# A change to a kernel

A Trainium2 kernel in Tile. Each change is traced through the code before it is run; then its result is given, and at the end why.

## The inputs

From the reference program:

~~~python
D_MODEL = 1024
BATCH = 1
SEQ = 256
DEPTH = 2
D_FF = 2816
RET_HEADS = 4
RET_QK_DIM = 128
RET_V_DIM = 128
RET_CHUNK = 128
MLA_HEADS = 8
MLA_NOPE = 64
MLA_ROPE = 32
MLA_V = 64
Q_LORA = 256
KV_LORA = 128
Q_BLOCK = 128
ROPE_THETA = 10000.0
EPS = 1e-6
RET_Q_W = RET_HEADS * RET_QK_DIM
RET_V_W = RET_HEADS * RET_V_DIM
IN_SPLITS = [RET_Q_W, RET_Q_W, RET_V_W, RET_V_W, Q_LORA, KV_LORA, MLA_ROPE]
IN_WIDTH = sum(IN_SPLITS)
IN_OFFSETS = list(np.cumsum(IN_SPLITS)[:-1])
MIX_WIDTH = RET_HEADS * RET_V_DIM + MLA_HEADS * MLA_V
kernel_name = "hybrid_retention_mla_macaron"
_drawn_inputs = setup_inputs
def setup_inputs(seed: int = 0) -> dict:
    key = jax.random.key(seed)
    ks = iter(jax.random.split(key, 32))
    L, D, F = DEPTH, D_MODEL, D_FF
    def w(shape, fan_in):
        return jax.random.normal(next(ks), shape, jnp.float32) * (fan_in ** -0.5)
    def gain(shape):
        return 1.0 + 0.02 * jax.random.normal(next(ks), shape, jnp.float32)
    x = jax.random.normal(next(ks), (BATCH, SEQ, D), jnp.float32)
    positions = jnp.broadcast_to(jnp.arange(SEQ, dtype=jnp.int32)[None], (BATCH, SEQ))
    return {
        "x": x,
        "positions": positions,
        "ffn1_norm": gain((L, D)),
        "ffn1_w_gate": w((L, D, F), D),
        "ffn1_w_up": w((L, D, F), D),
        "ffn1_w_down": w((L, F, D), F),
        "mix_norm": gain((L, D)),
        "w_in": w((L, D, IN_WIDTH), D),
        "ret_head_norm": gain((L, RET_HEADS, RET_V_DIM)),
        "q_lat_norm": gain((L, Q_LORA)),
        "w_uq": w((L, Q_LORA, MLA_HEADS * (MLA_NOPE + MLA_ROPE)), Q_LORA),
        "kv_lat_norm": gain((L, KV_LORA)),
        "w_ukv": w((L, KV_LORA, MLA_HEADS * (MLA_NOPE + MLA_V)), KV_LORA),
        "qn_nope": gain((L, MLA_NOPE)),
        "qn_rope": gain((L, MLA_ROPE)),
        "kn_nope": gain((L, MLA_NOPE)),
        "kn_rope": gain((L, MLA_ROPE)),
        "w_o": w((L, MIX_WIDTH, D), MIX_WIDTH),
        "ffn2_norm": gain((L, D)),
        "ffn2_w_gate": w((L, D, F), D),
        "ffn2_w_up": w((L, D, F), D),
        "ffn2_w_down": w((L, F, D), F),
    }
def setup_inputs(seed=0):
    import zlib
    import numpy as np
    out = dict(_drawn_inputs(seed))
    spreads = {}
    factors = {'ffn1_norm': 3.624,
     'ret_head_norm': 5.019,
     'q_lat_norm': 8.0,
     'kv_lat_norm': 8.0,
     'qn_nope': 8.0,
     'qn_rope': 8.0,
     'kn_nope': 8.0,
     'kn_rope': 8.0,
     'ffn2_norm': 5.107}
    for name, (base, spread) in spreads.items():
        noise = np.random.default_rng([zlib.crc32(name.encode()), seed]).standard_normal(out[name].shape)
        drawn = base * np.exp(spread * noise) if base else spread * noise
        out[name] = __import__('jax').numpy.asarray(drawn.astype(out[name].dtype))
    for name, factor in factors.items():
        out[name] = (out[name] * factor).astype(out[name].dtype)
    return out
~~~

## The kernel

This version passes the check below.

~~~python
import math
from contextlib import ExitStack
import numpy as np
import concourse.bacc as _bacc
import concourse.bass as bass
import concourse.tile as tile
from concourse import mybir
from concourse._compat import with_exitstack
from concourse.bass_utils import run_bass_kernel_spmd
from concourse.masks import make_identity
F32 = mybir.dt.float32
F32R = mybir.dt.float32r
I32 = mybir.dt.int32
AF = mybir.ActivationFunctionType
ALU = mybir.AluOpType
AX = mybir.AxisListType
P = 128
L = 2
D = 1024
KD = 8
S = 256
NT = 2
F = 2816
NF = 22
RH = 4
MH = 8
NOPE = 64
ROPE = 32
QK = NOPE + ROPE
EPS = 1e-6
SCALE = float(np.float32(QK) ** np.float32(-0.5))
NIF = 80
UW = 1024
RQ_SPLIT = [(0, 1, 2, 3), (4,), (5, 6, 7)]
RG_SPLIT = [(0, 1, 2, 3, 4), (5, 6, 7)]
C_MASK = 0
C_DEC = C_MASK + 384
C_INV = C_DEC + RH * 384
C_N3 = C_INV + NIF
C_N24 = C_N3 + 6
CW = C_N24 + 24
G_F1, G_MIX, G_F2, G_QL, G_KL, G_RH, G_QN, G_KN = 0, 8, 16, 24, 26, 27, 31, 32
GC = 33
GR = GC + 2 * ROPE
FFN_WIDTHS = [UW] * (2 * NF + NF)
WIDTHS = (FFN_WIDTHS + [2 * 416] * 4 + [UW] * 4 + [768] * 2 + [UW] + [UW] * 12 + [UW] * 8 + FFN_WIDTHS) * L
W_LAYER = sum(WIDTHS) // L
DN_ORDER = ([(d, k) for d in range(2) for k in range(NF - 2)] + [(d, k) for d in range(2) for k in (NF - 2, NF - 1)]
            + [(d, k) for d in range(2, KD) for k in range(NF)])
WO_ORDER = [(0, 0), (1, 0), (2, 0), (0, 1), (1, 1), (2, 1), (3, 0), (3, 1)]
def _short(v, bits):
    m, e = math.frexp(v)
    return math.ldexp(round(math.ldexp(m, bits)), e - bits)
@with_exitstack
def body(ctx: ExitStack, tc, xT_d, pos_d, cst_d, gn_d, w_d, out_d):
    nc = tc.nc
    const = ctx.enter_context(tc.tile_pool(name="const", bufs=1))
    wp = ctx.enter_context(tc.tile_pool(name="wp", bufs=3))
    xp = ctx.enter_context(tc.tile_pool(name="xp", bufs=1))
    hp = ctx.enter_context(tc.tile_pool(name="hp", bufs=1))
    tp = ctx.enter_context(tc.tile_pool(name="tp", bufs=2))
    ap = ctx.enter_context(tc.tile_pool(name="ap", bufs=1))
    sp = ctx.enter_context(tc.tile_pool(name="sp", bufs=2))
    mm2 = ctx.enter_context(tc.tile_pool(name="mm2", bufs=2, space=bass.MemoryType.PSUM))
    aux = ctx.enter_context(tc.tile_pool(name="aux", bufs=2, space=bass.MemoryType.PSUM))
    def ps2(name):
        return mm2.tile([P, 2, 512], F32, tag="mm2", name=name)
    def psS(name):
        return aux.tile([P, 512], F32, tag="sS", name=name)
    def ps1(name):
        return aux.tile([P, 512], F32, tag="aux", name=name)
    mm = nc.tensor.matmul
    tt = nc.vector.tensor_tensor
    stt = nc.vector.scalar_tensor_tensor
    ts = nc.vector.tensor_scalar
    act = nc.scalar.activation
    def split(h, lo, x, gain=None):
        if gain is None:
            act(out=h, in_=x, func=AF.Copy)
            tt(out=lo, in0=x, in1=h.bitcast(F32), op=ALU.subtract)
        else:
            act(out=h, in_=x, func=AF.Copy, scale=gain)
            stt(out=lo, in0=x, scalar=gain, in1=h.bitcast(F32), op0=ALU.mult, op1=ALU.subtract)
    units = []
    emitted = []
    off = [0]
    def add_unit(ncols, pieces=1, gains=None):
        units.append((off[0], ncols, pieces, gains))
        off[0] += ncols
        return len(units) - 1
    def emit_unit():
        o, n, pieces, gains = units[len(emitted)]
        i = len(emitted)
        assert n == WIDTHS[i]
        src = w_d[o * P:(o + n) * P].rearrange("(p c) -> p c", p=P)
        raw = wp.tile([P, UW], F32, tag="raw", name=f"raw{i}", bufs=4)
        hi = wp.tile([P, UW], F32R, tag="whi", name=f"whi{i}", bufs=7)
        lo = wp.tile([P, UW], F32R, tag="wlo", name=f"wlo{i}", bufs=7)
        step = n // pieces
        dstep = step if i < 4 else n
        for c in range(0, n, dstep):
            nc.sync.dma_start(out=raw[:, c:c + dstep], in_=src[:, c:c + dstep])
            if i == 0 and c == 0:
                nc.sync.dma_start(out=gn, in_=gn_d)
            if i < 2:
                xs = slice(UW * i + c, UW * i + c + dstep)
                nc.sync.dma_start(out=xt[:, xs], in_=xT_d[:, xs])
        segs = gains or [(c, step, None) for c in range(0, n, step)]
        for c, w, g in segs:
            split(hi[:, c:c + w], lo[:, c:c + w], raw[:, c:c + w], g)
        emitted.append((hi, lo))
    def get(i, ahead=2):
        while len(emitted) <= min(i + ahead, len(units) - 1):
            emit_unit()
        return emitted[i]
    xt = xp.tile([P, KD * S], F32, tag="x", name="x")
    x = [xt[:, d * S:(d + 1) * S] for d in range(KD)]
    gn = const.tile([P, L, GR], F32, name="gn")
    cst = const.tile([P, CW], F32, name="cst")
    posi = const.tile([P, NT], I32, name="posi")
    ident = const.tile([P, P], F32, name="ident")
    ones = const.tile([P, P], F32, name="ones")
    mhalf = const.tile([P, 8], F32, name="mhalf")
    plan = []
    for l in range(L):
        e = {}
        def ffn_units(first):
            gu = [add_unit(UW, 2 if first and f < 4 else 1) for f in range(2 * NF)]
            dn = [add_unit(UW) for _ in range(22)]
            return gu, dn
        e["f1"] = ffn_units(l == 0)
        e["ckq"] = [add_unit(2 * 416) for _ in range(4)]
        e["rq"] = [add_unit(UW) for _ in range(4)]
        gcol = lambda c: gn[:, l, c:c + 1]
        e["uq"] = [add_unit(768, 1, [(0, 768, gcol(G_QL + j))]) for j in range(2)]
        e["ukv"] = add_unit(1024, 1, [(0, 1024, gcol(G_KL))])
        for r in ("rg", "rk", "rv"):
            e[r] = [add_unit(UW) for _ in range(4)]
        hg = [(256 * j, 256, gcol(G_RH + j)) for j in range(RH)]
        e["wo"] = [add_unit(UW, 1, hg if half else None) for _, half in WO_ORDER]
        e["f2"] = ffn_units(False)
        plan.append(e)
    class Norm:
        pass
    def prep(d, st, gcol):
        xhl = hp.tile([P, 2, S], F32R, tag=f"xhl{d}", name=f"xhl{d}")
        split(xhl[:, 0], xhl[:, 1], x[d], gcol)
        st.xhl.append(xhl)
    def prep_sq(d, st, pool=False):
        sq = tp.tile([P, S], F32, tag="sq", name="sq", bufs=3)
        if pool:
            nc.gpsimd.tensor_tensor(out=sq, in0=x[d], in1=x[d], op=ALU.mult)
        else:
            act(out=sq, in_=x[d], func=AF.Square)
        if d == 0:
            st.acc = sq
        else:
            acc = tp.tile([P, S], F32, tag="acc", name="acc")
            (nc.gpsimd.tensor_tensor if pool else tt)(out=acc, in0=st.acc, in1=sq, op=ALU.add)
            st.acc = acc
    def new_norm():
        st = Norm()
        st.xhl = []
        return st
    def rsqrt(dst, src, k):
        if k <= 8:
            nc.gpsimd.tensor_tensor(out=dst, in0=src, in1=mhalf[:, :k], op=ALU.pow)
            return
        ts(out=dst.bitcast(I32), in0=src.bitcast(I32), scalar1=-0.5, scalar2=float(0x5F3759DF), op0=ALU.mult, op1=ALU.add)
        a = sp.tile([P, 48], F32, tag="nwa", name="nwa", bufs=1)[:, :k]
        b = sp.tile([P, 48], F32, tag="nwb", name="nwb", bufs=1)[:, :k]
        for _ in range(3):
            tt(out=a, in0=dst, in1=dst, op=ALU.mult)
            stt(out=b, in0=a, scalar=-0.5, in1=src, op0=ALU.mult, op1=ALU.mult)
            last = stt(out=dst, in0=b, scalar=1.5, in1=dst, op0=ALU.add, op1=ALU.mult)
        return last
    def rstd_of(st):
        ps = ps1("ss")
        for t in range(NT):
            tok = slice(t * P, (t + 1) * P)
            mm(out=ps[:, t:t + 1], lhsT=st.acc[:, tok], rhs=ones[:, 0:1], start=True, stop=True)
        ms = sp.tile([P, NT], F32, tag="ms", name="ms")
        ts(out=ms, in0=ps[:, :NT], scalar1=1.0 / D, scalar2=EPS, op0=ALU.mult, op1=ALU.add)
        st.ms = ms
    def rstd_rows(st):
        st.rstd = sp.tile([P, NT], F32, tag="rstd", name="rstd")
        rsqrt(st.rstd, st.ms, NT)
        st.dg = sp.tile([P, NT, P], F32, tag="dg", name="dg", bufs=1)
        for t in range(NT):
            ts(out=st.dg[:, t], in0=ident, scalar1=st.rstd[:, t:t + 1], scalar2=None, op0=ALU.mult)
    def rstd_bc(st):
        pb = ps1("rb")
        mm(out=pb[:, :S], lhsT=ones, rhs=st.dg.rearrange("p t c -> p (t c)"), start=True, stop=True)
        st.rbc = sp.tile([P, S], F32, tag="rbc", name="rbc", bufs=1)
        act(out=st.rbc, in_=pb[:, :S], func=AF.Copy)
    def block(ps, hi, lo, xhl, k, last):
        if k == 0:
            mm(out=ps, lhsT=hi, rhs=xhl.rearrange("p a s -> p (a s)"), start=True, stop=False)
            mm(out=ps[:, :S], lhsT=lo, rhs=xhl[:, 0], start=False, stop=False)
        else:
            mm(out=ps[:, :S], lhsT=lo, rhs=xhl[:, 0], start=False, stop=False)
            return mm(out=ps, lhsT=hi, rhs=xhl.rearrange("p a s -> p (a s)"), start=False, stop=last)
    def residual(d, ps, alpha):
        x1 = tp.tile([P, S], F32, tag="x1", name="x1")
        if alpha == 1.0:
            tt(out=x1, in0=ps[:, :S], in1=x[d], op=ALU.add)
            tt(out=x[d], in0=ps[:, S:], in1=x1, op=ALU.add)
        else:
            stt(out=x1, in0=ps[:, :S], scalar=alpha, in1=x[d], op0=ALU.mult, op1=ALU.add)
            stt(out=x[d], in0=ps[:, S:], scalar=alpha, in1=x1, op0=ALU.mult, op1=ALU.add)
    def ffn(st, gu, dn, nxt, gnext, first=False):
        h = []
        pgu = {}
        def gu_mm(f, ks=range(KD)):
            if f not in pgu:
                pgu[f] = ps2(f"gu{f}")
            ps = pgu[f]
            for k in ks:
                hi, lo = get(gu[2 * f + k // 4])
                for j in range(2):
                    c = slice((k % 4 * 2 + j) * P, (k % 4 * 2 + j + 1) * P)
                    m = block(ps[:, j], hi[:, c], lo[:, c], st.xhl[k], k, k == KD - 1)
            return m
        held = {}
        def gu_sum(f):
            ps = pgu.pop(f)
            a = tp.tile([P, 2, S], F32, tag="ga", name="ga")
            act(out=a, in_=ps[:, :, :S], func=AF.Copy)
            t = tp.tile([P, 2, S], F32, tag="gt", name="gt")
            tt(out=t, in0=ps[:, :, S:], in1=a, op=ALU.add)
            held[f] = t
        def gu_evict(f):
            if f not in held:
                gu_sum(f)
            t = held.pop(f)
            tt(out=t, in0=t, in1=st.rbc.unsqueeze(1).broadcast_to([P, 2, S]), op=ALU.mult)
            s = tp.tile([P, S], F32, tag="gs", name="gs")
            act(out=s, in_=t[:, 0], func=AF.Silu)
            hf = tp.tile([P, S], F32, tag="gh", name="gh")
            tt(out=hf, in0=s, in1=t[:, 1], op=ALU.mult)
            if f % 2 == 0:
                h.append(hp.tile([P, 2, 2, S], F32R, tag=f"h{f // 2}", name=f"h{f}"))
            hh = h[f // 2]
            split(hh[:, f % 2, 0], hh[:, f % 2, 1], hf)
        gu_mm(0)
        if first:
            m = gu_mm(1, range(6))
            with tc.issue_after(m.ins):
                rstd_of(st)
            rstd_rows(st)
            gu_mm(1, range(6, KD))
            gu_sum(0)
            m = gu_mm(2, range(3))
            with tc.issue_after(m.ins):
                rstd_bc(st)
            gu_evict(0)
            gu_evict(1)
            gu_mm(2, range(3, KD))
            gu_evict(2)
        else:
            rstd_of(st)
            rstd_rows(st)
            gu_mm(1, range(2))
            rstd_bc(st)
            gu_evict(0)
            gu_mm(1, range(2, KD))
            gu_evict(1)
        for f in range(3 if first else 2, NF):
            gu_mm(f)
            gu_evict(f)
        pss = {}
        for b, (d, k) in enumerate(DN_ORDER):
            if k == 0:
                pss[d] = (psS if d % 2 else ps1)(f"dn{d}")
            hi, lo = get(dn[b // 8])
            c = slice((b % 8) * P, (b % 8 + 1) * P)
            hk = h[k // 2][:, k % 2]
            if nxt is None and d == KD - 1:
                o = pss[d][:, :S]
                mm(out=o, lhsT=hi[:, c], rhs=hk[:, 0], start=(k == 0), stop=False)
                mm(out=o, lhsT=lo[:, c], rhs=hk[:, 0], start=False, stop=False)
                mm(out=o, lhsT=hi[:, c], rhs=hk[:, 1], start=False, stop=(k == NF - 1))
                if k == NF - 1:
                    stt(out=x[d], in0=o, scalar=0.5, in1=x[d], op0=ALU.mult, op1=ALU.add)
                    nc.sync.dma_start(out=out_d[d], in_=x[d])
                continue
            block(pss[d], hi[:, c], lo[:, c], hk, k, k == NF - 1)
            if k < NF - 1:
                continue
            residual(d, pss[d], 0.5)
            if nxt is not None:
                prep(d, nxt, gnext(d))
                prep_sq(d, nxt)
            else:
                nc.sync.dma_start(out=out_d[d], in_=x[d])
    def rope_tables():
        pf = const.tile([P, NT], F32, name="pf")
        nc.vector.tensor_copy(out=pf, in_=posi)
        two_pi = 2.0 * math.pi
        T1 = two_pi * 128.0
        a1 = _short(T1, 12)
        a2 = round((T1 - a1) * 2.0 ** 14) / 2.0 ** 14
        a3 = T1 - a1 - a2
        b1 = _short(two_pi, 12)
        b2 = two_pi - b1
        magic = 1.5 * 2.0 ** 23
        lim = 3.1415925
        cs = const.tile([P, 2, NT, NIF], F32, name="cs")
        ang = ap.tile([P, NT, NIF], F32, tag="rt0", name="ang")
        k1 = ap.tile([P, NT, NIF], F32, tag="rt1", name="k1")
        k2 = ap.tile([P, NT, NIF], F32, tag="rt2", name="k2")
        rr = ap.tile([P, 2, NT, NIF], F32, tag="rt3", name="rr")
        for t in range(NT):
            ts(out=ang[:, t], in0=cst[:, C_INV:C_INV + NIF], scalar1=pf[:, t:t + 1], scalar2=None, op0=ALU.mult)
        def rnd(k, src, period):
            ts(out=k, in0=src, scalar1=1.0 / period, scalar2=magic, op0=ALU.mult, op1=ALU.add)
            ts(out=k, in0=k, scalar1=magic, scalar2=None, op0=ALU.subtract)
        def sub(dst, k, c, src):
            stt(out=dst, in0=k, scalar=-c, in1=src, op0=ALU.mult, op1=ALU.add)
        rnd(k1, ang, T1)
        sub(ang, k1, a1, ang)
        sub(ang, k1, a2, ang)
        sub(k2, k1, a3, ang)
        rnd(k2, k2, two_pi)
        sub(ang, k2, b1, ang)
        sub(ang, k2, b2, ang)
        r = rr[:, 1]
        sub(r, k1, a3, ang)
        for edge, op, way in ((math.pi, ALU.is_gt, 1.0), (-math.pi, ALU.is_lt, -1.0)):
            ts(out=k1, in0=r, scalar1=edge, scalar2=None, op0=op)
            sub(r, k1, way * b1, r)
            sub(r, k1, way * b2, r)
        ts(out=r, in0=r, scalar1=lim, scalar2=-lim, op0=ALU.min, op1=ALU.max)
        stt(out=rr[:, 0], in0=r, scalar=-1.0, in1=r, op0=ALU.mult, op1=ALU.max)
        ts(out=rr[:, 0], in0=rr[:, 0], scalar1=-1.0, scalar2=math.pi / 2, op0=ALU.mult, op1=ALU.add)
        act(out=cs, in_=rr, func=AF.Sin)
        return cs
    def mix(l, st, e, cs, nxt, gnext):
        gcol = lambda c: gn[:, l, c:c + 1]
        def proj(us, width, ps, ks=range(KD), ahead=5):
            for k in ks:
                hi, lo = get(us[k // 2], ahead)
                c = slice((k % 2) * width, (k % 2 + 1) * width)
                for t in range(NT):
                    tok = slice(t * P, (t + 1) * P)
                    xh, xl = st.xhl[k][:, 0, tok], st.xhl[k][:, 1, tok]
                    o = ps[:, t, :width]
                    mm(out=o, lhsT=xh, rhs=hi[:, c], start=(k == 0), stop=False)
                    mm(out=o, lhsT=xh, rhs=lo[:, c], start=False, stop=False)
                    mm(out=o, lhsT=xl, rhs=hi[:, c], start=False, stop=(k == KD - 1))
            return ps
        pc = proj(e["ckq"], 416, ps2("ckq"))
        rstd_of(st)
        sv = sp.tile([P, 4, NT], F32, tag="sv", name="sv")
        ss = sp.tile([P, 3, NT], F32, tag="ss3", name="ss3")
        segs = ((0, 256), (256, 384), (384, 416))
        for t in range(NT):
            junk = tp.tile([P, 2 * S], F32, tag="ga", name="junk")
            for j, (a, b) in enumerate(segs):
                act(out=junk[:, a:b], in_=pc[:, t, a:b], func=AF.Square, accum_out=ss[:, j, t:t + 1])
        ts(out=sv[:, 0], in0=st.ms, scalar1=EPS, scalar2=None, op0=ALU.mult)
        tt(out=ss, in0=ss, in1=cst[:, C_N3:C_N3 + 6].rearrange("p (j t) -> p j t", t=NT), op=ALU.mult)
        tt(out=sv[:, 1:], in0=ss, in1=sv[:, 0:1].broadcast_to([P, 3, NT]), op=ALU.add)
        nc.vector.tensor_copy(out=sv[:, 0], in_=st.ms)
        rs = sp.tile([P, 4, NT], F32, tag="rs", name="rs")
        rsqrt(rs.rearrange("p j t -> p (j t)"), sv.rearrange("p j t -> p (j t)"), 8)
        rstd = rs[:, 0]
        ct = ap.tile([P, 3, NT, 64], F32, tag="ct", name="ct", bufs=1)
        for t in range(NT):
            r = rstd[:, t:t + 1]
            ts(out=ct[:, 0, t], in0=cs[:, 0, t, :64], scalar1=r, scalar2=None, op0=ALU.mult)
            ts(out=ct[:, 1, t], in0=cs[:, 1, t, :64], scalar1=r, scalar2=-1.0, op0=ALU.mult, op1=ALU.mult)
            ts(out=ct[:, 2, t], in0=cs[:, 1, t, :64], scalar1=r, scalar2=None, op0=ALU.mult)
        mq = ap.tile([P, NT, 4, 16], F32, tag="mq", name="mq", bufs=1)
        mk = ap.tile([P, NT, 4, 16], F32, tag="mk", name="mk", bufs=1)
        for m, go in ((mq, GC), (mk, GC + ROPE)):
            g1 = gn[:, l, go:go + 16].unsqueeze(1).broadcast_to([P, NT, 16])
            g2 = gn[:, l, go + 16:go + 32].unsqueeze(1).broadcast_to([P, NT, 16])
            cm, sm = cs[:, 0, :, 64:], cs[:, 1, :, 64:]
            gp = nc.gpsimd.tensor_tensor
            gp(out=m[:, :, 0], in0=cm, in1=g1, op=ALU.mult)
            gp(out=m[:, :, 1], in0=cm, in1=g2, op=ALU.mult)
            gp(out=m[:, :, 2], in0=sm, in1=g2, op=ALU.mult)
            gp(out=m[:, :, 3], in0=sm, in1=g1, op=ALU.mult)
        gqk = sp.tile([P, 1], F32, tag="gqk", name="gqk")
        nc.gpsimd.tensor_tensor(out=gqk, in0=gcol(G_QN), in1=gcol(G_KN), op=ALU.mult)
        def rot(dst, src, cosb, sinb, tmp, heads, n):
            sh = [P, heads, n]
            tt(out=tmp[:, :, 0], in0=src[:, :, 1], in1=sinb[0].broadcast_to(sh), op=ALU.mult)
            tt(out=tmp[:, :, 1], in0=src[:, :, 0], in1=sinb[1].broadcast_to(sh), op=ALU.mult)
            tt(out=dst[:, :, 0], in0=src[:, :, 0], in1=cosb[0].broadcast_to(sh), op=ALU.mult)
            tt(out=dst[:, :, 1], in0=src[:, :, 1], in1=cosb[1].broadcast_to(sh), op=ALU.mult)
            tt(out=dst[:, :, 0], in0=dst[:, :, 0], in1=tmp[:, :, 0], op=ALU.subtract)
            tt(out=dst[:, :, 1], in0=dst[:, :, 1], in1=tmp[:, :, 1], op=ALU.add)
        prq = ps2("rq")
        chl = []
        krt = []
        cns = []
        for t in range(NT):
            cn = tp.tile([P, 2 * S], F32, tag="gt", name="cn")
            for j, (a, b) in enumerate(segs):
                act(out=cn[:, a:b], in_=pc[:, t, a:b], func=AF.Copy, scale=rs[:, 1 + j, t:t + 1])
            cns.append(cn)
        for t in range(NT):
            proj(e["rq"], 512, prq, RQ_SPLIT[t], 3)
            cn = cns[t]
            pt = ps1("ctr")
            for j in range(3):
                nc.tensor.transpose(out=pt[:, j * P:(j + 1) * P], in_=cn[:, j * P:(j + 1) * P], identity=ident)
            ch = ap.tile([P, 2, 3, P], F32R, tag=f"chl{t}", name=f"chl{t}")
            split(ch[:, 0].rearrange("p j s -> p (j s)"), ch[:, 1].rearrange("p j s -> p (j s)"), pt[:, :384])
            chl.append(ch)
            kr = ap.tile([P, 1, 2, 16], F32, tag=f"kr{t}", name=f"kr{t}")
            kx = ap.tile([P, 1, 2, 16], F32, tag="kx", name="kx", bufs=2)
            m = mk[:, t]
            rot(kr, cn[:, 384:416].rearrange("p (o a b) -> p o a b", o=1, a=2),
                (m[:, 0:1], m[:, 1:2]), (m[:, 2:3], m[:, 3:4]), kx, 1, 16)
            krt.append(kr)
        def evict(ps, dst):
            for t in range(NT):
                act(out=dst[:, t], in_=ps[:, t], func=AF.Copy)
        def ret_rope(raw, tag, name):
            hv = raw.rearrange("p t (h a b) -> p t h a b", h=RH, a=2)
            x2 = hp.tile([P, NT, RH, 2, 64], F32, tag="h1", name="rx")
            for j in range(2):
                tt(out=x2[:, :, :, j], in0=hv[:, :, :, 1 - j],
                   in1=ct[:, 1 + j].unsqueeze(2).broadcast_to([P, NT, RH, 64]), op=ALU.mult)
            hf = raw.rearrange("p t (g b) -> p t g b", b=64)
            tt(out=hf, in0=hf, in1=ct[:, 0].unsqueeze(2).broadcast_to([P, NT, 2 * RH, 64]), op=ALU.mult)
            rf = raw.rearrange("p t c -> p (t c)")
            tt(out=rf, in0=rf, in1=x2.rearrange("p t h a b -> p (t h a b)"), op=ALU.add)
            out = hp.tile([P, RH, S], F32, tag=tag, name=name)
            for t in range(NT):
                pt = ps1("rtr")
                for h in range(RH):
                    nc.tensor.transpose(out=pt[:, h * P:(h + 1) * P], in_=raw[:, t, h * P:(h + 1) * P], identity=ident)
                act(out=out[:, :, t * P:(t + 1) * P], in_=pt.rearrange("p (h s) -> p h s", h=RH), func=AF.Copy)
            return out
        rqr = hp.tile([P, NT, 512], F32, tag="h8", name="rqr")
        proj(e["rq"], 512, prq, RQ_SPLIT[2], 3)
        evict(prq, rqr)
        qT = [hp.tile([P, 4, S], F32, tag=f"h{2 + i}", name=f"qT{i}") for i in range(2)]
        kT = [hp.tile([P, 4, S], F32, tag=f"h{4 + i}", name=f"kT{i}") for i in range(2)]
        vvt = hp.tile([P, NT, 512], F32, tag="h9", name="vv")
        vv = [vvt[:, t] for t in range(NT)]
        red = nc.vector.tensor_reduce
        qfs, kfs = [], []
        for t in range(NT):
            ch = chl[t]
            pq = ps2(f"q{t}")
            for half in range(2):
                o = pq[:, half, :384]
                for j in range(2):
                    hi, lo = get(e["uq"][j], 4)
                    c = slice(half * 384, half * 384 + 384)
                    mm(out=o, lhsT=ch[:, 0, j], rhs=hi[:, c], start=(j == 0), stop=False)
                    mm(out=o, lhsT=ch[:, 0, j], rhs=lo[:, c], start=False, stop=False)
                    mm(out=o, lhsT=ch[:, 1, j], rhs=hi[:, c], start=False, stop=(j == 1))
            hi, lo = get(e["ukv"], 4)
            pk = [ps1(f"k{t}"), ps1(f"v{t}")]
            for half in range(2):
                c = slice(half * 512, half * 512 + 512)
                mm(out=pk[half], lhsT=ch[:, 0, 2], rhs=hi[:, c], start=True, stop=False)
                mm(out=pk[half], lhsT=ch[:, 0, 2], rhs=lo[:, c], start=False, stop=False)
                mm(out=pk[half], lhsT=ch[:, 1, 2], rhs=hi[:, c], start=False, stop=True)
            qf = (hp if t else ap).tile([P, MH, QK], F32, tag="h7" if t else "qf", name="qf")
            act(out=qf.rearrange("p (a h) c -> p a (h c)", a=2), in_=pq[:, :, :384], func=AF.Copy)
            kf = (hp if t else ap).tile([P, MH, QK], F32, tag="h10" if t else "kf", name="kf")
            nc.vector.tensor_copy(out=kf[:, :, :NOPE], in_=pk[0].rearrange("p (h c) -> p h c", h=MH))
            act(out=vv[t], in_=pk[1], func=AF.Copy)
            act(out=kf[:, :, NOPE:], in_=krt[t].rearrange("p o a b -> p o (a b)").broadcast_to([P, MH, ROPE]), func=AF.Copy)
            qfs.append(qf)
            kfs.append(kf)
        prg = ps2("rg")
        get(e["rg"][3], 0)
        s24 = sp.tile([P, NT, 24], F32, tag="s24", name="s24")
        for t in range(NT):
            qf, kf = qfs[t], kfs[t]
            sqq = hp.tile([P, MH, QK], F32, tag="h1" if t else "h6", name="sqq")
            act(out=sqq, in_=qf, func=AF.Square)
            sqk = tp.tile([P, MH, NOPE], F32, tag="ga", name="sqk")
            act(out=sqk, in_=kf[:, :, :NOPE], func=AF.Square)
            red(out=s24[:, t, 0:8], in_=sqq[:, :, :NOPE], axis=AX.X, op=ALU.add)
            red(out=s24[:, t, 8:16], in_=sqq[:, :, NOPE:], axis=AX.X, op=ALU.add)
            red(out=s24[:, t, 16:24], in_=sqk, axis=AX.X, op=ALU.add)
        tt(out=s24, in0=s24, in1=cst[:, C_N24:C_N24 + 24].unsqueeze(1).broadcast_to([P, NT, 24]), op=ALU.mult)
        ts(out=s24, in0=s24, scalar1=EPS, scalar2=None, op0=ALU.add)
        r48 = sp.tile([P, NT, 24], F32, tag="r24", name="r24")
        newton = rsqrt(r48.rearrange("p t c -> p (t c)"), s24.rearrange("p t c -> p (t c)"), 48)
        for t in range(NT):
            qf, kf, r24 = qfs[t], kfs[t], r48[:, t]
            rb = lambda a, m: r24[:, a:a + MH].unsqueeze(2).broadcast_to([P, MH, m])
            tt(out=qf[:, :, :NOPE], in0=qf[:, :, :NOPE], in1=rb(0, NOPE), op=ALU.mult)
            qr = ap.tile([P, MH, 2, 16], F32, tag="qr", name="qr", bufs=1)
            tt(out=qr.rearrange("p h a b -> p h (a b)"), in0=qf[:, :, NOPE:], in1=rb(8, ROPE), op=ALU.mult)
            tt(out=kf[:, :, :NOPE], in0=kf[:, :, :NOPE], in1=rb(16, NOPE), op=ALU.mult)
            qx = ap.tile([P, MH, 2, 16], F32, tag="qx", name="qx", bufs=1)
            m = mq[:, t]
            rot(qf[:, :, NOPE:].rearrange("p h (a b) -> p h a b", a=2), qr,
                (m[:, 0:1], m[:, 1:2]), (m[:, 2:3], m[:, 3:4]), qx, MH, 16)
            proj(e["rg"], 512, prg, RG_SPLIT[t], 3 - RG_SPLIT[t][-1] // 2)
            for q4 in range(2):
                for src, dst, g in ((qf, qT, gqk[:QK]), (kf, kT, None)):
                    pt = ps1("qtr")
                    for h in range(4):
                        nc.tensor.transpose(out=pt[:QK, h * P:(h + 1) * P], in_=src[:, 4 * q4 + h], identity=ident)
                    o = dst[q4][:QK, :, t * P:(t + 1) * P]
                    i = pt[:QK].rearrange("p (h s) -> p h s", h=4)
                    if g is None:
                        act(out=o, in_=i, func=AF.Copy)
                    else:
                        act(out=o, in_=i, func=AF.Copy, scale=g)
        sg = [tp.tile([P, 512], F32, tag="gt", name="sg") for _ in range(NT)]
        for t in range(NT):
            act(out=sg[t], in_=prg[:, t], func=AF.Silu, scale=rstd[:, t:t + 1])
        with tc.issue_after(newton.ins):
            get(e["rk"][0], 2)
            rqT = ret_rope(rqr, "h0", "rqT")
        yhl = [None] * KD
        def head(h, po):
            ps = psS(f"s{h}")
            q, k = qT[h // 4][:QK, h % 4], kT[h // 4][:QK, h % 4]
            mm(out=ps[:, :P], lhsT=q[:, :P], rhs=k[:, :P], start=True, stop=True)
            mm(out=ps[:, P:384], lhsT=q[:, P:], rhs=k, start=True, stop=True)
            sm = ap.tile([P, 384], F32, tag="sm", name="sm", bufs=3)
            mx = sp.tile([P, 2], F32, tag="mx", name="mx", bufs=4)
            sums = sp.tile([P, 2], F32, tag="sums", name="sums", bufs=4)
            for t, (a, b) in enumerate(((0, P), (P, 384))):
                nc.vector.tensor_tensor_reduce(
                    out=sm[:, a:b], in0=ps[:, a:b], in1=cst[:, C_MASK + a:C_MASK + b], scale=-SCALE, scalar=3.0e38,
                    op0=ALU.add, op1=ALU.min, accum_out=mx[:, t:t + 1])
                act(out=sm[:, a:b], in_=sm[:, a:b], func=AF.Exp, bias=mx[:, t:t + 1],
                    scale=-1.0, accum_out=sums[:, t:t + 1])
            rc = sp.tile([P, 2], F32, tag="rc", name="rc", bufs=4)
            nc.vector.reciprocal(out=rc, in_=sums)
            for t, (a, b) in enumerate(((0, P), (P, 384))):
                act(out=sm[:, a:b], in_=sm[:, a:b], func=AF.Copy, scale=rc[:, t:t + 1])
            pp = ps1(f"pT{h}")
            for b in range(3):
                nc.tensor.transpose(out=pp[:, b * P:(b + 1) * P], in_=sm[:, b * P:(b + 1) * P], identity=ident)
            pT = ap.tile([P, 384], F32, tag="pT", name="pT", bufs=2)
            act(out=pT, in_=pp[:, :384], func=AF.Copy)
            r = slice(64 * (h % 2), 64 * (h % 2) + 64)
            c = slice(64 * h, 64 * h + 64)
            mm(out=po[r, :P], lhsT=vv[0][:, c], rhs=pT[:, :P], start=True, stop=True)
            mm(out=po[r, P:S], lhsT=vv[0][:, c], rhs=pT[:, P:S], start=True, stop=False)
            mm(out=po[r, P:S], lhsT=vv[1][:, c], rhs=pT[:, S:384], start=False, stop=True)
        rkr = hp.tile([P, NT, 512], F32, tag="h8", name="rkr")
        prk = ps2("rk")
        for h in range(MH):
            if h % 4 == 0:
                ym = hp.tile([P, 2, 2, S], F32R, tag=f"h{6 + h // 4}", name=f"ym{h // 4}")
            if h % 2 == 0:
                po = ps1(f"o{h // 2}")
            head(h, po)
            if h % 2 == 1:
                j = h % 4 // 2
                split(ym[:, j, 0], ym[:, j, 1], po[:, :S])
                yhl[RH + h // 2] = ym[:, j]
            if h < 4:
                proj(e["rk"], 512, prk, (2 * h, 2 * h + 1))
            if h == 3:
                evict(prk, rkr)
                prv = ps2("rv")
            if h == 4:
                rkT = ret_rope(rkr, "h1", "rkT")
                sd = []
                for r in range(RH):
                    ps = ps1(f"rs{r}")
                    mm(out=ps[:, :S], lhsT=rkT[:, r, :P], rhs=rqT[:, r], start=True, stop=True)
                    mm(out=ps[:, S:384], lhsT=rkT[:, r, P:], rhs=rqT[:, r, P:], start=True, stop=True)
                    sr = ap.tile([P, 384], F32, tag=f"sd{r}", name=f"sd{r}")
                    tt(out=sr, in0=ps[:, :384], in1=cst[:, C_DEC + 384 * r:C_DEC + 384 * (r + 1)], op=ALU.mult)
                    sd.append(sr)
            if h >= 4:
                proj(e["rv"], 512, prv, (2 * h - 8, 2 * h - 7))
        rv = hp.tile([P, NT, 512], F32, tag="h10", name="rv")
        for t in range(NT):
            ts(out=rv[:, t], in0=prv[:, t], scalar1=rstd[:, t:t + 1], scalar2=None, op0=ALU.mult)
        pss = {}
        def wo_unit(u):
            pr, half = WO_ORDER[u]
            if half == 0:
                if pr < 2:
                    pp = ps2(f"wo{pr}")
                    pss[pr] = [pp[:, 0], pp[:, 1]]
                else:
                    pss[pr] = [(psS if pr == 2 else ps1)(f"wo{pr}{i}") for i in range(2)]
            hi, lo = get(e["wo"][u])
            for ki in range(4):
                for i in range(2):
                    c = slice((2 * ki + i) * P, (2 * ki + i + 1) * P)
                    k = ki if half else 4 + ki
                    block(pss[pr][i], hi[:, c], lo[:, c], yhl[k], 4 * half + ki, half == 1 and ki == 3)
            if half:
                for i in range(2):
                    d = 2 * pr + i
                    residual(d, pss[pr][i], 1.0)
                    prep(d, nxt, gnext(d))
                    prep_sq(d, nxt)
        yr = [hp.tile([P, 2, 2, S], F32R, tag=f"h{i}", name=f"yr{i}") for i in range(2)]
        yn = hp.tile([P, NT, RH, P], F32, tag="h8", name="yn")
        pys = []
        for t in range(NT):
            py = ps1(f"ry{t}")
            for h in range(RH):
                c = slice(h * P, (h + 1) * P)
                if t == 0:
                    mm(out=py[:, c], lhsT=sd[h][:, :P], rhs=rv[:, 0, c], start=True, stop=True)
                else:
                    mm(out=py[:, c], lhsT=sd[h][:, P:S], rhs=rv[:, 0, c], start=True, stop=False)
                    mm(out=py[:, c], lhsT=sd[h][:, S:], rhs=rv[:, 1, c], start=False, stop=True)
            pys.append(py)
        for t in range(NT):
            py = pys[t]
            sq = tp.tile([P, RH, P], F32, tag="ga", name="ysq")
            act(out=sq.rearrange("p h e -> p (h e)"), in_=py, func=AF.Square)
            ss = sp.tile([P, RH], F32, tag="yss", name="yss")
            red(out=ss, in_=sq, axis=AX.X, op=ALU.add)
            ts(out=ss, in0=ss, scalar1=1.0 / P, scalar2=EPS, op0=ALU.mult, op1=ALU.add)
            ry = sp.tile([P, RH], F32, tag="yr", name="yr")
            rsqrt(ry, ss, RH)
            tt(out=yn[:, t].rearrange("p h e -> p (h e)"), in0=py, in1=sg[t], op=ALU.mult)
            tt(out=yn[:, t], in0=yn[:, t], in1=ry.unsqueeze(2).broadcast_to([P, RH, P]), op=ALU.mult)
        for u in range(2):
            wo_unit(u)
        for t in range(NT):
            pt = ps1("ytr")
            for h in range(RH):
                nc.tensor.transpose(out=pt[:, h * P:(h + 1) * P], in_=yn[:, t, h], identity=ident)
            tok = slice(t * P, (t + 1) * P)
            for i in range(2):
                split(yr[i][:, :, 0, tok], yr[i][:, :, 1, tok],
                      pt[:, i * S:(i + 1) * S].rearrange("p (h s) -> p h s", h=2))
        for h in range(RH):
            yhl[h] = yr[h // 2][:, h % 2]
        for u in range(2, 8):
            wo_unit(u)
    st = new_norm()
    nc.vector.memset(ones, 1.0)
    nc.gpsimd.memset(mhalf, -0.5)
    warm = const.tile([P, 1], F32, name="warm")
    act(out=warm, in_=ones[:, 0:1], func=AF.Silu)
    pw = ps1("warm")
    for _ in range(10):
        mm(out=pw[:, :P], lhsT=ones, rhs=ones, start=True, stop=True)
    get(0, 1)
    for d in range(KD):
        prep(d, st, gn[:, 0, G_F1 + d:G_F1 + d + 1])
    get(3, 0)
    for d in range(KD):
        prep_sq(d, st, True)
    make_identity(nc, ident)
    cs = None
    for l in range(L):
        e = plan[l]
        col = lambda base, ll=l: (lambda d: gn[:, ll, base + d:base + d + 1])
        n1 = new_norm()
        ffn(st, *e["f1"], n1, col(G_MIX), l == 0)
        if l == 0:
            nc.sync.dma_start(out=cst, in_=cst_d)
            nc.sync.dma_start(out=posi, in_=pos_d)
            cs = rope_tables()
        n2 = new_norm()
        mix(l, n1, e, cs, n2, col(G_F2))
        if l + 1 < L:
            st = new_norm()
            ffn(n2, *e["f2"], st, col(G_F1, l + 1))
        else:
            ffn(n2, *e["f2"], None, None)
def _consts():
    c = np.zeros((P, CW), np.float32)
    tri = np.where(np.arange(P)[:, None] >= np.arange(P)[None, :], 0.0, -1e30).astype(np.float32)
    c[:, C_MASK:C_MASK + P] = tri
    c[:, C_MASK + 2 * P:C_MASK + 3 * P] = tri
    lg = np.log(1.0 - 2.0 ** (-5.0 - np.arange(RH, dtype=np.float64)))
    m = np.arange(P)[:, None]
    cc = np.arange(S)[None, :]
    rel = cc - m
    for h in range(RH):
        dec = np.where(rel >= 0, np.exp(np.maximum(rel, 0) * lg[h]), 0.0) * P ** -0.5
        c[:, C_DEC + 384 * h:C_DEC + 384 * h + S] = dec
        c[:, C_DEC + 384 * h + S:C_DEC + 384 * (h + 1)] = dec[:, :P]
    o = C_INV
    for dim in (P, ROPE):
        e = np.arange(0, dim, 2, dtype=np.float32) / np.float32(dim)
        inv = np.float32(1.0) / (10000.0 ** e.astype(np.float64)).astype(np.float32)
        c[:, o:o + dim // 2] = inv
        o += dim // 2
    c[:, C_N3:C_N3 + 6] = np.repeat(np.array([1 / 256, 1 / 128, 1 / 32], np.float32), NT)
    c[:, C_N24:C_N24 + 24] = np.repeat(np.array([1 / 64, 1 / 32, 1 / 64], np.float32), 8)
    return c
def _pack_w(l, a):
    out = np.empty((P, W_LAYER), np.float32)
    o = 0
    def put(blk):
        nonlocal o
        n = blk.size // P
        out[:, o:o + n] = blk.reshape(P, n)
        o += n
    def ffn(p):
        g = a[p + "_w_gate"][l].reshape(KD, P, NF, P)
        u = a[p + "_w_up"][l].reshape(KD, P, NF, P)
        gu = np.stack([g, u], axis=3)
        put(gu.transpose(1, 2, 0, 3, 4))
        wd = a[p + "_w_down"][l].reshape(NF, P, KD, P)
        put(np.stack([wd[k, :, d] for d, k in DN_ORDER], axis=1))
    ffn("ffn1")
    w = a["w_in"][l].reshape(KD, P, -1)
    put(w[:, :, 2048:].transpose(1, 0, 2))
    put(w[:, :, :512].transpose(1, 0, 2))
    put(a["w_uq"][l].reshape(2, P, 768).transpose(1, 0, 2))
    kv = a["w_ukv"][l].reshape(P, MH, 2, 64)
    put(kv.transpose(0, 2, 1, 3))
    for j in (3, 1, 2):
        put(w[:, :, 512 * j:512 * (j + 1)].transpose(1, 0, 2))
    wo = a["w_o"][l].reshape(2, 4, P, 4, 2, P)
    for pr, half in WO_ORDER:
        put(wo[1 - half, :, :, pr].transpose(1, 0, 2, 3))
    ffn("ffn2")
    assert o == W_LAYER
    return out
def _pack_g(a):
    g = np.ones((P, L, GR), np.float32)
    for l in range(L):
        for name, c, k in (("ffn1_norm", G_F1, 8), ("mix_norm", G_MIX, 8), ("ffn2_norm", G_F2, 8),
                           ("q_lat_norm", G_QL, 2), ("kv_lat_norm", G_KL, 1), ("ret_head_norm", G_RH, 4)):
            g[:, l, c:c + k] = a[name][l].reshape(k, P).T
        g[:NOPE, l, G_QN] = a["qn_nope"][l]
        g[:NOPE, l, G_KN] = a["kn_nope"][l]
        g[:, l, GC:GC + ROPE] = a["qn_rope"][l][None]
        g[:, l, GC + ROPE:] = a["kn_rope"][l][None]
    return g
def kernel(**inputs):
    a = {k: np.asarray(v) for k, v in inputs.items()}
    xT = np.ascontiguousarray(a["x"].reshape(S, KD, P).transpose(2, 1, 0).reshape(P, KD * S))
    pos = np.ascontiguousarray(a["positions"].reshape(NT, P).T)
    cols = np.concatenate([_pack_w(l, a) for l in range(L)], axis=1)
    ends = np.cumsum(WIDTHS)
    w = np.concatenate([cols[:, e - n:e].ravel() for e, n in zip(ends, WIDTHS)])
    arrays = {"xT": xT, "pos": pos, "cst": _consts(), "gains": _pack_g(a), "w": w}
    nc = _bacc.Bacc("TRN2", target_bir_lowering=False, num_devices=1)
    aps = [nc.dram_tensor(k, v.shape, mybir.dt.from_np(v.dtype), kind="ExternalInput").ap()
           for k, v in arrays.items()]
    out = nc.dram_tensor("out_0_dram", (KD, P, S), F32, kind="ExternalOutput").ap()
    with tile.TileContext(nc) as tc:
        body(tc, *aps, out)
    nc.compile()
    r = run_bass_kernel_spmd(nc, [arrays], core_ids=[0])
    o = r.results[0]["out_0_dram"].reshape(D, S).T
    return np.ascontiguousarray(o).reshape(1, S, D)
~~~

## The check

Each version is built for the chip and then run in the instruction-level simulator with its race detector on. The run must end, and the outputs must be finite and agree with the reference within bounds. A version can fail by a data race, a semaphore race, a deadlock, NaN or inf, wrong values, a read of memory that it has not written, or a refusal by the build. The simulator fills memory that was never written with NaN and refuses most reads of bytes that still belong to an earlier tile. Tile gives a tile its slot at its first write; tiles of one tag take their slots in the order in which the code first writes them, while other ready work may be reordered; a deadlock over slots is found when the kernel is built. The race detector takes semaphore waits and drains, with what follows from them, as order. Queue order serves between TensorE's matmuls and transposes, except in the row-tile case below; on another engine it does not order a compute instruction's write after an earlier compute instruction's read, whatever the distance. It also counts as data races, when nothing orders them, two engines on one PSUM bank and 32-partition quadrant, reads included; two matmuls from different row tiles of one tiling mode into one bank and quadrant; and two Pool instructions in which different Q7 cores both read or both write the same 16 partitions, the cores being counted from each operand's start partition. A wait on an engine's compute instruction covers its earlier compute instructions. Most reads of SBUF or PSUM bytes last written under another tensor's name are refused, padding included.

## Change 1, to the kernel above

~~~diff
--- before.py
+++ after.py
@@ -200,6 +200,26 @@
         else:
             mm(out=ps[:, :S], lhsT=lo, rhs=xhl[:, 0], start=False, stop=False)
             return mm(out=ps, lhsT=hi, rhs=xhl.rearrange("p a s -> p (a s)"), start=False, stop=last)
+    turn = [0]
+    def block_run(blocks):
+        m = None
+        def his():
+            for ps, hi, lo, xhl, first, last in blocks:
+                mm(out=ps, lhsT=hi, rhs=xhl.rearrange("p a s -> p (a s)"), start=first,
+                   stop=last and lo_before and not first)
+        def los(which):
+            for ps, hi, lo, xhl, first, last in blocks:
+                if which(first):
+                    mm(out=ps[:, :S], lhsT=lo, rhs=xhl[:, 0], start=False, stop=last and not (lo_before and not first))
+        lo_before = turn[0] == 1 or any(last for *_, last in blocks)
+        if lo_before:
+            los(lambda first: not first)
+            his()
+            los(lambda first: first)
+        else:
+            his()
+            los(lambda first: True)
+        turn[0] = 0 if lo_before else 1
     def residual(d, ps, alpha):
         x1 = tp.tile([P, S], F32, tag="x1", name="x1")
         if alpha == 1.0:
@@ -215,12 +235,22 @@
             if f not in pgu:
                 pgu[f] = ps2(f"gu{f}")
             ps = pgu[f]
-            for k in ks:
-                hi, lo = get(gu[2 * f + k // 4])
-                for j in range(2):
-                    c = slice((k % 4 * 2 + j) * P, (k % 4 * 2 + j + 1) * P)
-                    m = block(ps[:, j], hi[:, c], lo[:, c], st.xhl[k], k, k == KD - 1)
-            return m
+            if first and f < 3:
+                for k in ks:
+                    hi, lo = get(gu[2 * f + k // 4])
+                    for j in range(2):
+                        c = slice((k % 4 * 2 + j) * P, (k % 4 * 2 + j + 1) * P)
+                        m = block(ps[:, j], hi[:, c], lo[:, c], st.xhl[k], k, k == KD - 1)
+                return m
+            for u in range(2):
+                sel = [k for k in ks if k // 4 == u]
+                if not sel:
+                    continue
+                hi, lo = get(gu[2 * f + u])
+                turn[0] = u
+                block_run([(ps[:, j], hi[:, (k % 4 * 2 + j) * P:(k % 4 * 2 + j + 1) * P],
+                            lo[:, (k % 4 * 2 + j) * P:(k % 4 * 2 + j + 1) * P], st.xhl[k], k == 0, k == KD - 1)
+                           for k in sel for j in range(2)])
         held = {}
         def gu_sum(f):
             ps = pgu.pop(f)
@@ -269,6 +299,20 @@
             gu_mm(f)
             gu_evict(f)
         pss = {}
+        turn[0] = 0
+        group = []
+        def flush(ds):
+            if group:
+                block_run(list(group))
+                group.clear()
+            for d in ds:
+                residual(d, pss[d], 0.5)
+                if nxt is not None:
+                    prep(d, nxt, gnext(d))
+                    prep_sq(d, nxt)
+                else:
+                    nc.sync.dma_start(out=out_d[d], in_=x[d])
+        done = []
         for b, (d, k) in enumerate(DN_ORDER):
             if k == 0:
                 pss[d] = (psS if d % 2 else ps1)(f"dn{d}")
@@ -276,6 +320,9 @@
             c = slice((b % 8) * P, (b % 8 + 1) * P)
             hk = h[k // 2][:, k % 2]
             if nxt is None and d == KD - 1:
+                if group:
+                    flush(done)
+                    done = []
                 o = pss[d][:, :S]
                 mm(out=o, lhsT=hi[:, c], rhs=hk[:, 0], start=(k == 0), stop=False)
                 mm(out=o, lhsT=lo[:, c], rhs=hk[:, 0], start=False, stop=False)
@@ -284,15 +331,12 @@
                     stt(out=x[d], in0=o, scalar=0.5, in1=x[d], op0=ALU.mult, op1=ALU.add)
                     nc.sync.dma_start(out=out_d[d], in_=x[d])
                 continue
-            block(pss[d], hi[:, c], lo[:, c], hk, k, k == NF - 1)
-            if k < NF - 1:
-                continue
-            residual(d, pss[d], 0.5)
-            if nxt is not None:
-                prep(d, nxt, gnext(d))
-                prep_sq(d, nxt)
-            else:
-                nc.sync.dma_start(out=out_d[d], in_=x[d])
+            group.append((pss[d], hi[:, c], lo[:, c], hk, k == 0, k == NF - 1))
+            if k == NF - 1:
+                done.append(d)
+            if b % 8 == 7 or b == len(DN_ORDER) - 1:
+                flush(done)
+                done = []
     def rope_tables():
         pf = const.tile([P, NT], F32, name="pf")
         nc.vector.tensor_copy(out=pf, in_=posi)
@@ -587,11 +631,11 @@
                 else:
                     pss[pr] = [(psS if pr == 2 else ps1)(f"wo{pr}{i}") for i in range(2)]
             hi, lo = get(e["wo"][u])
-            for ki in range(4):
-                for i in range(2):
-                    c = slice((2 * ki + i) * P, (2 * ki + i + 1) * P)
-                    k = ki if half else 4 + ki
-                    block(pss[pr][i], hi[:, c], lo[:, c], yhl[k], 4 * half + ki, half == 1 and ki == 3)
+            if u == 0:
+                turn[0] = 0
+            block_run([(pss[pr][i], hi[:, (2 * ki + i) * P:(2 * ki + i + 1) * P],
+                        lo[:, (2 * ki + i) * P:(2 * ki + i + 1) * P], yhl[ki if half else 4 + ki],
+                        half == 0 and ki == 0, half == 1 and ki == 3) for ki in range(4) for i in range(2)])
             if half:
                 for i in range(2):
                     d = 2 * pr + i
~~~

### Trace

1. Hunks in order.
- `block_run` is new: it issues a list of (ps, hi, lo, xhl, first, last) entries in one of two orders, steered by `turn[0]` and `any(last ...)`. It touches PSUM banks and start/stop flags.
- `gu_mm`: for `first and f < 3` the old loop stays. Otherwise there is one `block_run` per weight unit u on the mm2 banks.
- Before the `dn` loop: `turn[0] = 0`, `group`, `flush`, `done`. Residual, prep and output DMA move into `flush`.
- The `dn` loop: blocks gather up to `b % 8 == 7`, then run. The last output tile (d = 7, no next norm) flushes first.
- `wo_unit`: eight blocks per unit go through `block_run`, with `turn[0] = 0` only at u = 0.

2. `block_run` by itself. With `lo_before` false, `his()` issues every hi, with `start=first`, then every lo with `start=False`. With `lo_before` true, `los(lambda first: not first)` goes first, then `his()`, then the los whose own entry has `first`. The test is per entry, not per PSUM tile. Question: can one list hold k = 0 of a tile and also k = 1, 2, … of that tile while `lo_before` is true? Then the lo of k = 1 is issued before the hi whose `start=True` opens the bank. This needs real lists.

3. Gate/up lists. For f = 3, u = 0: `turn[0] = 0`, k = 0..3, j = 0, 1, no last, so hi first: k = 0 opens bank j, k = 1..3 add, then all los add. For u = 1: `turn[0] = 1`, k = 4..7, no first in the list, so los add into an open group and `his()` ends with stop at k = 7 (`last and lo_before and not first`). In the later FFNs, `gu_mm(1, range(2))` gives k = 0, 1 with turn 0, and `range(2, KD)` gives k = 2, 3 with turn 0 and then u = 1. No list with turn 1 contains k = 0. `turn[0] = u` fixes it each time, so this place is sound.

4. Return values: the new branch of `gu_mm` returns None. Users of m are `m = gu_mm(1, range(6))` and `m = gu_mm(2, range(3))` under `if first`, where f < 3 takes the old branch and returns m. Both last blocks there have k > 0, where `block` returns a matmul.

5. Down lists by hand, layer 0, first FFN. `DN_ORDER` has d0 k0..19 (b 0..19), d1 k0..19 (b 20..39), then (0,20),(0,21),(1,20),(1,21) at b 40..43, then d2 from b 44.
- b 0..7: turn 0, d0 k0..7, hi first. turn becomes 1.
- b 8..15: d0 k8..15, lo first, no first entry. turn 0.
- b 16..23: d0 k16..19 and d1 k0..3, no last, hi first, so d1's start comes first. turn 1.
- b 24..31: d1 k4..11, lo first. turn 0.
- b 32..39: d1 k12..19, hi first. turn 1.
- b 40..47: (0,20),(0,21),(1,20),(1,21),(2,0),(2,1),(2,2),(2,3). turn is 1 and two entries are last, so `lo_before` is true.

6. The b 40..47 list in issue order. The los with `first` false: d0 k20, k21; d1 k20, k21; then d2 k1, k2, k3 into `pss[2][:, :S]` with `start=False`. Only after that does `his()` issue d2 k0 with `start=True`, then hi k1..k3, and last the lo of k0. So d2's very first write is an accumulating matmul into a freshly taken bank. PE matmuls land in issue order, so nothing puts the start ahead of them.

7. What that first write meets. The Trainium skill's PSUM page says that a matmul without `first_mm` adds where the has_written bit is set and overwrites where it is clear, and that bits belong to physical banks. `pss[2]` comes from `ps1`, tag "aux", two slots. Earlier tiles of that tag are, in order, warm, ss, rb, dn0; dn0 is still live at b 44, so dn2 gets the other slot. By alternation that is rb's slot (warm and rb in one, ss and dn0 in the other). rb was written by `mm(out=pb[:, :S], lhsT=ones, ..., start=True, stop=True)`: 128 partitions, columns 0..255, bits set there. The lo of d2 k1 covers the same 128 partitions and columns 0..255. Every element therefore adds onto rb's values, which means reading bytes last written under another tile's name.

8. Should that accumulation not be refused, the effect goes on. The hi of d2 k0, `start=True` over the full 512 columns, clears the bits and overwrites, so the three lo products vanish. The sum is finite but lacks the weight residuals for k1..k3. The size is that of the float32r remainder, small per element. The Trainium skill does not say how many bits float32r keeps, so the output error cannot be put in numbers. Later norms carry gains near 8 in q and k, which makes the softmax sharp.

9. The remaining down lists. b 64..71: d2 k20, k21 then d3 k0..5, last present, so d3 k1..k5 meet the same order. d4 begins at b 88, alone in its list with turn 0, so it is correct. d5 (b 110, list 104..111) has k1 early; d6 (b 132) has k1..3; d7 (b 154) has k1..5 where a next norm exists. The pattern recurs in every FFN.

10. Flush and done. At b 47 `flush([0, 1])` runs both residuals after all matmuls of the list. At b 154 in the last FFN, `if group: flush(done)` empties (6,20),(6,21) with done = [6], and then the direct path handles d7. No tile is lost, and a list never spans two weight units because `b // 8` is constant in it. In `flush`, pss entries are still held, so the ordering of residual reads follows Tile's tracking.

11. `wo_unit`. u0 (0,0): turn 0, hi first, then turn 1. u1 (1,0): turn 1, with ki = 0 first for i = 0, 1, so lo of ki 1..3 goes into wo1's banks ahead of the start. This is the same fault, in an mm2 slot. u2 (2,0): turn 0, correct. u3, u4, u5 carry last and no first. u6 (3,0): turn 0. u7 carries last.

12. Weighing. Engine rules, operand shapes and slots are unchanged, and there is no new cross-engine sharing of a bank. The fault is certain on every schedule and met first at b 40..47 of layer 0's first FFN. There an accumulating matmul opens dn2 on bits set by an earlier tile. With a simulator that follows the written bits and refuses bytes held under another name, the forecast is a refused read of another tile's data. Wrong values would be the next outcome if the accumulation slipped through, and a pass remains possible only if the lost residuals stay within the bounds.

Verdict before the run: it reads memory that it has not written, or goes out of bounds (chance of passing: 13 in 100).

### Result

The version read memory that it had not written, or went out of bounds.

~~~text
RuntimeError: Attempt to read data for psum tensor dn2_1566 (id: 28) accessed memory that's potentially conflicting with
  - rb_314 (line 71, id: 6)
~~~

## Trying a fix

Steps 6 and 7 found this: `dn2_1566` (id 28) is the tile the early `los` accumulates into, and `rb_314` (line 71, id 6) names its slot's old bytes. `which` must test the tile, not the entry; that also mends d3, d5–d7 and wo1.

~~~diff
--- before.py
+++ after.py
@@ -203,21 +203,23 @@
     turn = [0]
     def block_run(blocks):
-        m = None
+        opened = [e[0] for e in blocks if e[4]]
+        def opens(ps):
+            return any(q is ps for q in opened)
         def his():
             for ps, hi, lo, xhl, first, last in blocks:
                 mm(out=ps, lhsT=hi, rhs=xhl.rearrange("p a s -> p (a s)"), start=first,
-                   stop=last and lo_before and not first)
+                   stop=last and lo_before and not opens(ps))
         def los(which):
             for ps, hi, lo, xhl, first, last in blocks:
-                if which(first):
-                    mm(out=ps[:, :S], lhsT=lo, rhs=xhl[:, 0], start=False, stop=last and not (lo_before and not first))
+                if which(ps):
+                    mm(out=ps[:, :S], lhsT=lo, rhs=xhl[:, 0], start=False, stop=last and not (lo_before and not opens(ps)))
         lo_before = turn[0] == 1 or any(last for *_, last in blocks)
         if lo_before:
-            los(lambda first: not first)
+            los(lambda ps: not opens(ps))
             his()
-            los(lambda first: first)
+            los(opens)
         else:
             his()
-            los(lambda first: True)
+            los(lambda ps: True)
         turn[0] = 0 if lo_before else 1
     def residual(d, ps, alpha):
~~~

Every lo of a tile opened in the list now follows its `start=True` hi. Identity holds for `pss[d]` and `pss[pr][i]`, which are stored objects; the fresh `ps[:, j]` slices never meet a first entry with `lo_before` true. No list holds both first and last of one tile, so stops stay last. The deferred residuals keep at most two tiles live per tag. What remains is the changed summation order, a small risk. Chance of passing: 88 in 100.

The patched version passed the check.

The run confirms that testing the tile instead of the entry removes the refused read and keeps the outputs within bounds; the patched version was not run on a chip. It cures the fault. In lists with `lo_before` true, the lo matmuls of a tile opened there now trail all the his, so part of the lo-first order is given up. The edited `stop` arguments keep their values in the lists built here. `gu_mm` makes fresh `ps[:, j]` slices, so `opens` would miss a tile there if a list with `turn[0] == 1` ever held k = 0.

## Why change 1 failed

The deciding rule, from the PSUM page of the Trainium skill, is that a matmul without `first_mm` adds where the written bit is set and overwrites where it is clear. The refusal is the checker's own.

Before the change `block` also put lo before hi for k > 0, but each tile's k == 0 hi came earlier.

A chip would be harmed: d2 k0's later start overwrites the bank, so three lo products are lost.

The trace in hindsight. The forecast was right. Steps 6 and 7 decided it: an accumulating matmul is d2's first write, and the slot's earlier holder was derived from the order warm, ss, rb, dn0. Step 7's "By alternation" was an inference that the message confirms. Step 8's doubt about whether the accumulation would be refused is settled: it is. How large the error from the lost products would be stays open. The same fault in d3, d5, d6 and d7 (step 9) and in wo1 (step 11) was not reached by the failing run; in the patched version `opens` holds those lo matmuls back as well.

To carry over. When accumulating matmuls are regrouped or reordered, check for each accumulation group that its start matmul is issued before the group's other matmuls. A flag carried by the single entry does not tell whether the tile is opened in that list.
